# Convolution stage: fourth tile's taps redivided between the Scalar/Pool path and the Vector engine, with the scratch rotation, gain reloads, weight-rest placement and transpose order adjusted

A Trainium2 kernel in raw Bass, reviewed for correctness before it was run.

## The reference

~~~python
import math
import jax, jax.numpy as jnp
from jax import lax
import numpy as np
D_MODEL = 1024
BATCH = 1
SEQ = 256
DEPTH = 2
N_MIXERS = 2
N_CONV_LAYERS = (DEPTH + 1) // 2
N_ATTN_LAYERS = DEPTH // 2
D_FF = 2816
CONV_WIDTH = 31
DIFF_HEAD_DIM = 64
N_DIFF_HEADS = D_MODEL // (2 * DIFF_HEAD_DIM)
Q_BLOCK = 128
EPS = 1e-6
kernel_name = "hybrid_conformer_conv_diff_attn_macaron"
def _rmsnorm(x, g):
    xf = x.astype(jnp.float32)
    y = xf * lax.rsqrt(jnp.mean(xf * xf, axis=-1, keepdims=True) + EPS)
    return (y * g.astype(jnp.float32)).astype(x.dtype)
def _layernorm(x, g, b):
    xf = x.astype(jnp.float32)
    mu = jnp.mean(xf, axis=-1, keepdims=True)
    var = jnp.mean(jnp.square(xf - mu), axis=-1, keepdims=True)
    y = (xf - mu) * lax.rsqrt(var + EPS)
    return (y * g.astype(jnp.float32) + b.astype(jnp.float32)).astype(x.dtype)
def _swiglu_ffn(h, w_in, w_out):
    gu = h @ w_in
    gate, up = jnp.split(gu, 2, axis=-1)
    return (jax.nn.silu(gate) * up) @ w_out
def _conformer_conv(h, w_in, b_in, dw, dw_b, ln_g, ln_b, w_out, b_out):
    ab = h @ w_in + b_in
    a, b = jnp.split(ab, 2, axis=-1)
    u = a * jax.nn.sigmoid(b)
    u = lax.conv_general_dilated(
        u, dw[:, None, :].astype(u.dtype), window_strides=(1,),
        padding=[(CONV_WIDTH - 1, 0)],
        dimension_numbers=("NWC", "WIO", "NWC"),
        feature_group_count=D_MODEL) + dw_b
    u = _layernorm(u, ln_g, ln_b)
    u = jax.nn.silu(u)
    return u @ w_out + b_out
def _diff_attention(h, w_qkv, q_norm, k_norm, lq1, lk1, lq2, lk2, subln_g, w_out, layer_idx):
    B, S, _ = h.shape
    H, d = N_DIFF_HEADS, DIFF_HEAD_DIM
    lambda_init = 0.8 - 0.6 * math.exp(-0.3 * layer_idx)
    qkv = h @ w_qkv
    q, k, v = jnp.split(qkv, 3, axis=-1)
    q = _rmsnorm(q.reshape(B, S, H, 2, d), q_norm)
    k = _rmsnorm(k.reshape(B, S, H, 2, d), k_norm)
    v = v.reshape(B, S, H, 2 * d)
    q = jnp.transpose(q, (0, 2, 3, 1, 4)) * (1.0 / math.sqrt(d))
    k = jnp.transpose(k, (0, 2, 3, 1, 4))
    v = jnp.transpose(v, (0, 2, 1, 3))
    lam = (jnp.exp(jnp.sum(lq1.astype(jnp.float32) * lk1.astype(jnp.float32)))
           - jnp.exp(jnp.sum(lq2.astype(jnp.float32) * lk2.astype(jnp.float32)))
           + lambda_init)
    slopes = jnp.exp2(-8.0 * jnp.arange(1, H + 1, dtype=jnp.float32) / H)
    n_blk = S // Q_BLOCK
    q_blocks = jnp.moveaxis(q.reshape(B, H, 2, n_blk, Q_BLOCK, d), 3, 0)
    k_pos = jnp.arange(S)
    def block(args):
        qb, bi = args
        s = jnp.einsum("bhcqd,bhckd->bhcqk", qb, k).astype(jnp.float32)
        q_pos = bi * Q_BLOCK + jnp.arange(Q_BLOCK)
        dist = (q_pos[:, None] - k_pos[None, :]).astype(jnp.float32)
        bias = -slopes[:, None, None] * jnp.abs(dist)[None]
        s = jnp.where((dist >= 0)[None, None, None], s + bias[None, :, None], -jnp.inf)
        p = jax.nn.softmax(s, axis=-1)
        a = p[:, :, 0] - lam * p[:, :, 1]
        return jnp.einsum("bhqk,bhke->bhqe", a.astype(v.dtype), v)
    o = lax.map(block, (q_blocks, jnp.arange(n_blk)))
    o = jnp.transpose(o, (1, 0, 3, 2, 4)).reshape(B, S, H, 2 * d)
    o = _rmsnorm(o, subln_g) * (1.0 - lambda_init)
    return o.reshape(B, S, H * 2 * d) @ w_out
def setup_inputs(seed: int = 0) -> dict:
    key = jax.random.key(seed)
    ks = jax.random.split(key, 24)
    D, F, W, H, d = D_MODEL, D_FF, CONV_WIDTH, N_DIFF_HEADS, DIFF_HEAD_DIM
    NC, NA = N_CONV_LAYERS, N_ATTN_LAYERS
    nrm = lambda k, shape, s: jax.random.normal(k, shape, jnp.float32) * s
    gain = lambda k, shape: 1.0 + nrm(k, shape, 0.02)
    return {
        "x": nrm(ks[0], (BATCH, SEQ, D), 1.0),
        "ffn_norm": gain(ks[1], (DEPTH, 2, D)),
        "ffn_w_in": nrm(ks[2], (DEPTH, 2, D, 2 * F), D ** -0.5),
        "ffn_w_out": nrm(ks[3], (DEPTH, 2, F, D), F ** -0.5),
        "mix_norm": gain(ks[4], (DEPTH, D)),
        "conv_w_in": nrm(ks[5], (NC, D, 2 * D), D ** -0.5),
        "conv_b_in": nrm(ks[6], (NC, 2 * D), 0.02),
        "conv_dw": nrm(ks[7], (NC, W, D), W ** -0.5),
        "conv_dw_b": nrm(ks[8], (NC, D), 0.02),
        "conv_ln_g": gain(ks[9], (NC, D)),
        "conv_ln_b": nrm(ks[10], (NC, D), 0.02),
        "conv_w_out": nrm(ks[11], (NC, D, D), D ** -0.5),
        "conv_b_out": nrm(ks[12], (NC, D), 0.02),
        "attn_w_qkv": nrm(ks[13], (NA, D, 3 * D), D ** -0.5),
        "attn_q_norm": gain(ks[14], (NA, d)),
        "attn_k_norm": gain(ks[15], (NA, d)),
        "attn_lq1": nrm(ks[16], (NA, d), 0.1),
        "attn_lk1": nrm(ks[17], (NA, d), 0.1),
        "attn_lq2": nrm(ks[18], (NA, d), 0.1),
        "attn_lk2": nrm(ks[19], (NA, d), 0.1),
        "attn_subln_g": gain(ks[20], (NA, 2 * d)),
        "attn_w_out": nrm(ks[21], (NA, D, D), D ** -0.5),
    }
def reference(x, ffn_norm, ffn_w_in, ffn_w_out, mix_norm,
              conv_w_in, conv_b_in, conv_dw, conv_dw_b, conv_ln_g, conv_ln_b, conv_w_out, conv_b_out,
              attn_w_qkv, attn_q_norm, attn_k_norm, attn_lq1, attn_lk1, attn_lq2, attn_lk2,
              attn_subln_g, attn_w_out):
    for i in range(DEPTH):
        x = x + 0.5 * _swiglu_ffn(_rmsnorm(x, ffn_norm[i, 0]), ffn_w_in[i, 0], ffn_w_out[i, 0])
        h = _rmsnorm(x, mix_norm[i])
        j = i // N_MIXERS
        if i % N_MIXERS == 0:
            m = _conformer_conv(h, conv_w_in[j], conv_b_in[j], conv_dw[j], conv_dw_b[j],
                                conv_ln_g[j], conv_ln_b[j], conv_w_out[j], conv_b_out[j])
        else:
            m = _diff_attention(h, attn_w_qkv[j], attn_q_norm[j], attn_k_norm[j],
                                attn_lq1[j], attn_lk1[j], attn_lq2[j], attn_lk2[j],
                                attn_subln_g[j], attn_w_out[j], i)
        x = x + m
        x = x + 0.5 * _swiglu_ffn(_rmsnorm(x, ffn_norm[i, 1]), ffn_w_in[i, 1], ffn_w_out[i, 1])
    return x
_drawn_inputs = setup_inputs
def setup_inputs(seed=0):
    import zlib
    import numpy as np
    out = dict(_drawn_inputs(seed))
    spreads = {}
    factors = {'ffn_norm': 3.373,
     'mix_norm': 2.917,
     'conv_b_in': 3.73,
     'conv_ln_g': 3.484,
     'conv_ln_b': 3.742,
     'attn_q_norm': 7.459,
     'attn_k_norm': 7.827,
     'attn_subln_g': 6.488}
    for name, (base, spread) in spreads.items():
        noise = np.random.default_rng([zlib.crc32(name.encode()), seed]).standard_normal(out[name].shape)
        drawn = base * np.exp(spread * noise) if base else spread * noise
        out[name] = __import__('jax').numpy.asarray(drawn.astype(out[name].dtype))
    for name, factor in factors.items():
        out[name] = (out[name] * factor).astype(out[name].dtype)
    return out
~~~

## The kernel before

This version passed the check below.

Parts that the change does not touch are left out, as marked.

~~~python
import math
from contextlib import ExitStack
import numpy as np
import concourse.bass as bass
from concourse import mybir
ALU = mybir.AluOpType
ACT = mybir.ActivationFunctionType
F32 = mybir.dt.float32
F32R = mybir.dt.float32r
AX_X = mybir.AxisListType.X
P = 128
D = 1024
T = 256
TT = T // P
KT = D // P
F = 2816
W = 31
PAD = W - 1
H = 8
DH = 64
EPS = 1e-6
DEPTH = 2
LAMBDA_INIT = 0.8 - 0.6 * math.exp(-0.3 * 1)
HUGE = 3e38
FAR = 1e36
CH = 256
FCH = F // CH
BANK = 512
UNIT = 2048
HALF = UNIT // 2
RAW = 3
RING = 6
AHEAD = 4
PIECED = 3
WARM = 10
XT_PIECES = [1, 2, 4, 8]
FIRST_CHUNKS = 3
MIX = 7552
VK = 5
DVE_TILES = 4
MORE = 10
MORE_PAIRS = MORE // 2
PAIRS = MORE_PAIRS - (-W // 2)
ROWS = W + 3
PC = 64
GROUPS = (D - VK * P) // PC
SHIFTS = 16
LAG = SHIFTS - 1
HALVES = 2 * GROUPS
HALF_COLS = SHIFTS * PC
DIAG_RING = 4
STAGES = [("ffn", 0, 0, FCH), ("conv", 0, 0, 2 * D // BANK), ("ffn", 0, 1, FCH),
          ("ffn", 1, 0, FCH), ("attn", 1, 0, 3 * D // BANK), ("ffn", 1, 1, FCH)]
SECOND = {"ffn": FCH, "conv": KT // 2, "attn": KT // 2}
UNIT0, CHUNK0, OUT0, FFN0 = [], [], [], []
_u = _c = _o = _f = 0
for _kind, _, _, _chunks in STAGES:
    UNIT0.append(_u)
    CHUNK0.append(_c)
    OUT0.append(_o)
    FFN0.append(_f)
    _u += 2 * _chunks + SECOND[_kind]
    _c += _chunks
    _o += _chunks if _kind != "attn" else 0
    _f += _kind == "ffn"
UNITS = _u
CONV, ATTN = 1, 4
OUT_GROUPS = [(0, 4), (4, 2), (6, 2)]
POWERS = [("turn", 0, 0), ("turn", 1, 0), ("ln", 0, 0), ("turn", 2, 0), ("turn", 3, 0), ("turn", 4, 0)] \
    + [("qk", m, t) for m in range(4) for t in range(TT)] \
    + [("out", g, t) for g in range(len(OUT_GROUPS)) for t in range(TT)] + [("turn", 5, 0)]
POWER_AT = {key: n for n, key in enumerate(POWERS)}
QKV_BLOCKS = [0, 4, 1, 5, 2, 6, 8, 9, 3, 7, 10, 11]
Q_AND_K = [0, 1, 2, 4]
VALUES = [3, 5]
PAIR = 2
GROUP = 4
TURNOVER = 14
SC_SLOTS = 3
AT_SLOTS = 8
STEPS = H * TT
AT_CHUNK = [7, 16, 23]
LATE = 12
DVE_TAPS = DVE_TILES * W - MORE
TAPS_DONE = [DVE_TAPS - 2 * LATE - 3, DVE_TAPS - 2 * LATE - 2, DVE_TAPS - 1, DVE_TAPS]
POOL_RESTS = (5, 10)
def trunk(nc, x, ffn_norm, mix_norm, conv_b_in, conv_b_out,
          attn_q_norm, attn_k_norm, attn_lq1, attn_lk1, attn_lq2, attn_lk2, attn_subln_g,
          shape_ident, x_turned, shape_dist, conv_table, conv_diags, conv_row, units, out):
    with ExitStack() as ctx:
        def sb(name, shape, dt=F32):
            return ctx.enter_context(nc.sbuf_tensor(name, shape, dt))
        def sem(name):
            return ctx.enter_context(nc.semaphore(name))
        raw = [sb(f"raw{i}", [P, UNIT]) for i in range(RAW)]
        w_hi = [sb(f"w_hi{i}", [P, UNIT], F32R) for i in range(RING)]
        w_lo = [sb(f"w_lo{i}", [P, UNIT], F32R) for i in range(RING)]
        xs = sb("xs", [P, TT, D])
        xg = sb("xg", [P, TT, D])
        gain = sb("gain", [P, 2, D])
        a_hi = sb("a_hi", [P, KT, T], F32R)
        a_lo = sb("a_lo", [P, KT, T], F32R)
        h_hi = sb("h_hi", [P, 2, 2, T], F32R)
        h_lo = sb("h_lo", [P, 2, 2, T], F32R)
        hs = sb("hs", [P, 2, TT, CH])
# ... lines 106 to 116 left out
        acc = ctx.enter_context(nc.psum_tensor("acc", [P, 4, BANK], F32))
        pg = ctx.enter_context(nc.psum_tensor("pg", [P, 2, BANK], F32))
        pt = ctx.enter_context(nc.psum_tensor("pt", [P, 2, BANK], F32))
# ... lines 120 to 216 left out
        diag_loaded_again = [sem(f"diag_loaded_again{i}") for i in range(DIAG_RING)]
        diag_used = sem("diag_used")
        ones_set = sem("ones_set")
        row_loaded = sem("row_loaded")
# ... lines 221 to 225 left out
        u_placed = sem("u_placed")
        tap_done = sem("tap_done")
        product_done = sem("product_done")
        pair_summed = sem("pair_summed")
        c_turned = sem("c_turned")
        ln_b_set = sem("ln_b_set")
        ln_done = [sem(f"ln_done{j}") for j in range(KT // 2)]
# ... lines 233 to 248 left out
        pr_done = sem("pr_done")
        p_turned = sem("p_turned")
        p_placed = sem("p_placed")
        o_done = sem("o_done")
        osq_done = sem("osq_done")
        on_done = sem("on_done")
        on_turned = sem("on_turned")
        o_hi_done = sem("o_hi_done")
        o_lo_done = sem("o_lo_done")
        block = ctx.enter_context(nc.Block())
        def by_tensor(s, c):
            return c == FCH - 1 or s == 0 and c < FIRST_CHUNKS
        def out_factors(of, g, t):
            h0, count = OUT_GROUPS[g]
            return of[:, t, h0:h0 + count]
        def out_heads(of, g):
            h0, count = OUT_GROUPS[g]
            return of[:, h0 % GROUP * P:(h0 % GROUP + count) * P]
        def by_parity(j):
            return (pg, pt)[j // 2][:, j % 2, :].rearrange("p (i n) -> p i n", i=2)
        def gates(c, t):
            return pt[:, c % 2, t * CH:(t + 1) * CH]
        places = [gain[:, n // 2, n % 2 * 2 * T:(n % 2 + 1) * 2 * T] for n in range(4)] + [sil.rearrange("p t n -> p (t n)")]
        more_sum, pair_sum = places[0], places[1]
        more = more_sum[:, 0:T]
        def pair_at(p):
            if p < MORE_PAIRS:
                return places[p]
            q = p - MORE_PAIRS
            return places[2 + (q - 1) % 3] if q else pair_sum
        def pair_free(p):
            if p < MORE_PAIRS:
                return 0
            return p - 4 if p < MORE_PAIRS + 4 else p - 3
        def pair_delays(p):
            if p < MORE_PAIRS:
                return DVE_TILES - 1, range(2 * p, 2 * p + 2), 2 * p + 2
            q = p - MORE_PAIRS
            return DVE_TILES, range(2 * q, min(2 * q + 2, W)), MORE + min(2 * q + 2, W)
        def norm_turn(kt):
            if kt < 2:
                return acc[:, 2 + kt, 0:T]
            return (pg[:, 1, :], pt[:, 0, :], pt[:, 1, :])[kt // 2 - 1][:, kt % 2 * T:(kt % 2 + 1) * T]
        @block.sync
        def _(sp):
            def load(n):
                if n >= RAW:
                    sp.wait_ge(lo_done, 2 * (n - RAW + 1))
                sp.dma_start(raw[n % RAW][:, :], units[n]).then_inc(raw_ready[n % RAW], 16)
            def load_diags(h):
                sp.wait_ge(diag_used, h - DIAG_RING + 1)
                sp.dma_start(diags[:, h % DIAG_RING, :], conv_diags[h]).then_inc(diag_loaded_again[h % DIAG_RING], 16)
            def load_quarter(n, k):
                cols = slice(k * BANK, (k + 1) * BANK)
                sp.dma_start(raw[n][:, cols], units[n][:, cols]).then_inc(quarter_ready[n][k], 16)
# ... lines 304 to 321 left out
            for n in range(PIECED, UNITS):
# ... lines 323 to 327 left out
                if n == UNIT0[CONV] + 12:
                    for h in range(DIAG_RING, HALVES):
                        load_diags(h)
            for half in range(2):
# ... lines 332 to 337 left out
        def _(pool):
            gains = [ffn_norm[0, 0], mix_norm[0], ffn_norm[0, 1], ffn_norm[1, 0], mix_norm[1], ffn_norm[1, 1]]
            def load_gain(n):
                pool.dma_start(gain[:, n % 2, :], gains[n].partition_broadcast(P)).then_inc(gain_loaded[n % 2], 16)
            def load_diags(h):
                pool.dma_start(diags[:, h, :], conv_diags[h]).then_inc(diag_loaded[h], 16)
            def rest_half(n, half):
                pool.wait_ge(hi_done, 2 * n + half + 1)
                cols = slice(half * HALF, (half + 1) * HALF)
                nc.gpsimd.tensor_tensor(w_lo[n % RING][:, cols], raw[n % RAW][:, cols],
                                        w_hi[n % RING][:, cols].bitcast(F32), ALU.subtract).then_inc(lo_done, 1)
            def rests(n):
                pool.wait_ge(lo_done, 2 * n)
                for half in range(2):
                    rest_half(n, half)
            def sum_pair(p):
                to = more_sum if p < MORE_PAIRS else pair_sum
                _, delays, products = pair_delays(p)
                n = len(delays) * T
                pool.wait_ge(product_done, products)
                if p > 1:
                    pool.wait_ge(pair_summed, p - 1)
                nc.gpsimd.tensor_tensor(to[:, 0:n], to[:, 0:n], pair_at(p)[:, 0:n], ALU.add).then_inc(pair_summed, 1)
            def fold(dst, src, summed):
                pool.wait_ge(pair_summed, summed)
                nc.gpsimd.tensor_tensor(dst, src[:, 0:T], src[:, T:2 * T], ALU.add).then_inc(pair_summed, 1)
            def set_bias(h):
                if h >= 2:
                    pool.wait_ge(mx_done, 2 * h - 2)
                nc.gpsimd.tensor_scalar(bias[:, h % 2, :], dist, -2.0 ** (-8.0 * (h + 1) / H), None, ALU.mult).then_inc(bias_set, 1)
            nc.gpsimd.memset(up[:, :, 0:PAD], 0.0).then_inc(pad_zero, 1)
            nc.gpsimd.memset(up2[:, :, 0:LAG], 0.0).then_inc(pad_zero, 1)
            nc.gpsimd.memset(exponent[:, :], -0.5).then_inc(exponent_set, 1)
            nc.gpsimd.memset(ones[:, :], 1.0).then_inc(ones_set, 1)
            pool.wait_ge(exponent_set, 1)
            for n, (kind, a, t) in enumerate(POWERS):
                src, dst = {"turn": lambda: (msq[:, a, :], rstd[:, a, :]), "ln": lambda: (ln_v, ln_r),
                            "qk": lambda: (grp[:, t, :], grr[:, t, :]),
                            "out": lambda: (out_factors(gro, a, t), out_factors(grro, a, t))}[kind]()
                if kind == "qk" and a == t == 0:
                    pool.wait_ge(chunk_out, 2 * OUT0[ATTN])
                    pool.wait_ge(dist_loaded, 16)
                    set_bias(0)
                    set_bias(1)
                if kind == "turn" and a == CONV:
                    for half in range(2):
                        pool.wait_ge(turned, 4 * (CONV - 1) + 2 * half + 2)
                        cols = slice(half * BANK, (half + 1) * BANK)
                        pool.dma_start(b_in[:, :, cols], conv_b_in[0].rearrange("(g n) -> g n", g=2)[:, cols]
                                       .partition_broadcast(P)).then_inc(bin_loaded[half], 16)
                pool.wait_ge(mean_done, n + 1)
                nc.gpsimd.tensor_tensor(dst, src, exponent[:, 0:src.shape[-1]], ALU.pow).then_inc(power_done, 1)
                if kind == "qk" and t == 1:
                    for h in ([2], [3], [4, 5, 6, 7], [])[a]:
                        set_bias(h)
                if kind == "turn" and a == 0:
                    pool.wait_ge(hi_done, 2 * 8)
                    load_gain(1)
                    pool.dma_start(dist[:, :], shape_dist).then_inc(dist_loaded, 16)
                    pool.dma_start(table, conv_table).then_inc(table_loaded, 16)
                    pool.dma_start(b_out, conv_b_out[0].partition_broadcast(P)).then_inc(b_out_loaded, 16)
                if kind == "turn" and CONV < a < 4:
                    pool.wait_ge(xg_ready, 4 * a)
                    load_gain(a + 2)
                if kind == "turn" and a == 0:
                    for h in range(DIAG_RING):
                        pool.wait_ge(hi_done, 2 * (12 + 2 * h))
                        load_diags(h)
                if kind == "turn" and a == CONV:
                    pool.dma_start(row, conv_row).then_inc(row_loaded, 16)
                    for w in range(*POOL_RESTS):
                        rests(UNIT0[CONV] + w)
                    for p in range(1, MORE_PAIRS):
                        sum_pair(p)
                    fold(more, more_sum, MORE_PAIRS - 1)
                    for p in range(MORE_PAIRS + 1, PAIRS):
                        sum_pair(p)
                    fold(cv[:, DVE_TILES, :], pair_sum, PAIRS - 1)
                    pool.wait_ge(pair_summed, PAIRS)
                    load_gain(a + 1)
                    load_gain(a + 2)
                    rests(UNIT0[CONV] + POOL_RESTS[1])
                if kind == "turn" and a == CONV + 1:
                    pool.wait_ge(x_ready, 4 * (CONV + 1))
                    with nc.allow_non_contiguous_dma(reason="per-feature vectors, once"):
                        for c in range(2):
                            for b, v in enumerate((attn_q_norm, attn_k_norm)):
                                pool.dma_start(gq[c * DH:(c + 1) * DH, b:b + 1],
                                               v[0].rearrange("(d a) -> d a", a=1)).then_inc(at_loaded, 16)
                        pool.dma_start(gs, attn_subln_g[0].rearrange("(d a) -> d a", a=1)).then_inc(at_loaded, 16)
                    for b, v in enumerate((attn_lq1, attn_lk1, attn_lq2, attn_lk2)):
                        pool.dma_start(lam4[:, b, :], v[0].partition_broadcast(P)).then_inc(at_loaded, 16)
        @block.tensor
        def _(pe):
            def unit_ready(n, i=0):
                pe.wait_ge(lo_done, 2 * (n + 1) + i * 2 * RING)
            def products(dst, stat_hi, stat_lo, moves, first, last, begins, ends=None, rests=None):
                for j, (m_hi, _) in enumerate(moves):
                    mm = pe.matmul(dst[j], stat_hi, m_hi, start=first, stop=False)
                    if begins and j == 0:
                        mm.then_inc(unit_begun, 1)
                for j, (_, m_lo) in enumerate(moves):
                    pe.matmul(dst[j], stat_hi, m_lo, start=False, stop=False)
                if rests is not None:
                    pe.wait_ge(s_lo_done, rests)
# ... lines 443 to 446 left out
            def first_unit(n, part, banks, hooks={}, i=0, norm=None):
# ... lines 448 to 453 left out
                for j, (k, t) in enumerate(pieces):
# ... lines 455 to 465 left out
                    end = kt == KT - 1
                    products([banks[t]], a_hi[:, kt, tok], a_lo[:, kt, tok], [(hi[:, cols], lo[:, cols])],
                             kt == 0, end, j == 0, chunk_done if end else None)
            def early_unit(n, banks):
# ... lines 470 to 489 left out
            def second_unit(s, n, left, first, last, hooks={}, i=0, by_tile=False, rests=None):
                unit_ready(n, i)
                hi, lo = w_hi[n % RING], w_lo[n % RING]
                def part(k, t, halves, end, begins):
                    s_hi, s_lo = left(k)
                    tok = slice(t * P, (t + 1) * P)
                    moves = [(hi[:, k * D + h * BANK:k * D + (h + 1) * BANK],
                              lo[:, k * D + h * BANK:k * D + (h + 1) * BANK]) for h in halves]
                    products([acc[:, 2 * t + h, :] for h in halves], s_hi[:, tok], s_lo[:, tok], moves,
                             first and k == 0, end, begins, acc_done if end else None,
                             rests + k if rests is not None and t == 0 else None)
# ... lines 501 to 515 left out
            def turn(r, half, t):
# ... lines 517 to 521 left out
                mm.then_inc(turned, 1)
            def warm_up(count):
                for _ in range(count):
                    pe.matmul(pg[:, 0, :], h_hi[:, 0, 0, 0:P], h_hi[:, 0, :, :].rearrange("p k n -> p (k n)"),
                              start=True, stop=True)
# ... lines 527 to 571 left out
            def conv(s):
                u, c0 = UNIT0[s], CHUNK0[s]
                chunks = STAGES[s][3]
                def turn_u(c):
                    pe.wait_ge(chunk_out, 2 * (c0 + c + 1))
# ... lines 577 to 582 left out
                    mm.then_inc(u_turned, 1)
                for c in range(chunks):
                    banks = [(acc if c % 2 else pg)[:, t, :] for t in range(TT)]
                    if c >= 2:
# ... lines 587 to 599 left out
                def taps(g):
                    pe.wait_ge(u_placed, VK + g // 2 + 1)
                    for h in (2 * g, 2 * g + 1):
# ... lines 603 to 606 left out
                        for i in range(SHIFTS // 2):
                            b = h % 2 * (SHIFTS // 2) + i
                            mm = pe.matmul(sums(VK + g // 2)[:, :, g % 2 * PC:(g % 2 + 1) * PC], up2[:, g, LAG - b:LAG - b + P],
                                           diags[:, h % DIAG_RING, i * P:(i + 1) * P], start=False, stop=b == SHIFTS - 1 and g in (1, GROUPS - 1))
                        mm.then_inc(diag_used, 1)
                def turn_tile(k):
                    if k < DVE_TILES:
                        pe.wait_ge(tap_done, TAPS_DONE[k | 1])
                    else:
                        pe.wait_ge(pair_summed, PAIRS)
                    for i in range(2):
                        mm = pe.transpose(by_parity(k // 2)[:, i, k % 2 * P:(k % 2 + 1) * P],
                                          cv[:, k, :].rearrange("p (m i) -> p i m", i=2)[:, i, :], ident)
                    return mm
                pe.wait_ge(pad_zero, 2)
                pe.wait_ge(ones_set, 1)
                biases(VK, VK + 1)
                taps(0)
                turn_u(chunks - 1)
                taps(1)
                biases(VK + 1, KT)
                for g in range(2, 5):
                    taps(g)
                turn_tile(0)
                turn_tile(1).then_inc(c_turned, 1)
                turn_tile(4).then_inc(c_turned, 1)
                taps(5)
                def keep_warm(count):
                    spare = w_hi[(u + 2 * chunks) % RING]
                    for _ in range(count):
                        pe.matmul(acc[:, 1, :], spare[:, 0:P], spare[:, 0:BANK], start=True, stop=True)
                unit_ready(u + 2 * chunks)
                keep_warm(3)
                turn_tile(2)
                turn_tile(3).then_inc(c_turned, 1)
                def norm_back(j):
                    pe.wait_ge(ln_done[j], 2)
                    for k in range(2):
                        for i in range(2):
                            mm = pe.transpose(norm_turn(2 * j + k)[:, i * P:(i + 1) * P],
                                              xg[:, i, (2 * j + k) * P:(2 * j + k + 1) * P], ident)
                    mm.then_inc(n_turned, 1)
                keep_warm(13)
                norm_back(0)
                norm_back(1)
                keep_warm(1)
                for w in range(KT // 2 - 1):
                    hooks = {0: lambda w=w: pe.wait_ge(s_hi_done, 2 * w + 1),
                             1 if w == 0 else 2: lambda w=w: pe.wait_ge(s_hi_done, 2 * w + 2)}
                    if w == 0:
                        hooks[2] = lambda: pe.wait_ge(act_done, 2)
                        hooks[3] = lambda: norm_back(2)
                    if w == 1:
                        hooks[1] = lambda: norm_back(3)
                    second_unit(s, u + 2 * chunks + w, a_left(w), w == 0, False, hooks, by_tile=w == 0, rests=2 * w + 1)
                pe.wait_ge(s_lo_done, KT)
                second_unit(s, u + 2 * chunks + KT // 2 - 1, a_left(KT // 2 - 1), False, True)
            def attn(s):
                u = UNIT0[s]
# ... lines 666 to 754 left out
            warm_up(WARM)
            for s, (kind, _, _, _) in enumerate(STAGES):
                {"ffn": ffn, "conv": conv, "attn": attn}[kind](s)
        @block.scalar
        def _(act):
# ... lines 760 to 861 left out
            def conv(s):
                u, c0 = UNIT0[s], CHUNK0[s]
                chunks = STAGES[s][3]
                def place(c):
                    act.wait_ge(u_turned, c + 1)
                    for k in (2 * c, 2 * c + 1):
# ... lines 868 to 875 left out
                        mm.then_inc(u_placed, 1)
                def sigmoids(c):
                    for t in range(TT):
                        act.wait_ge(ab_done, 2 * c + t + 1)
                        nc.scalar.activation(gates(c, t), ab[:, t, CH:2 * CH], ACT.Sigmoid).then_inc(sig_done, 1)
                def products(p0, p1):
                    for p in range(p0, p1):
                        k, delays, _ = pair_delays(p)
                        if p in (0, MORE_PAIRS):
                            act.wait_ge(u_placed, k + 1)
                        if pair_free(p):
                            act.wait_ge(pair_summed, pair_free(p))
                        for j in delays:
                            dst, src, weight = pair_at(p)[:, j % 2 * T:(j % 2 + 1) * T], up[:, k, j:j + T], chan[:, k, j:j + 1]
                            if j == 0:
                                mm = nc.scalar.activation(dst, src, ACT.Identity, bias=chan[:, k, W:W + 1], scale=weight)
                            else:
                                mm = nc.scalar.activation(dst, src, ACT.Copy, scale=weight)
                            mm.then_inc(product_done, 1)
                act.wait_ge(table_loaded, 16)
                enter(s)
                for c in range(chunks):
                    if c:
                        tick(u + 2 * c, 0, lambda: place(c - 1))
                    if c == chunks - 1:
                        products(MORE_PAIRS, MORE_PAIRS + 4)
                    tick(u + 2 * c + 1)
                    if c == chunks - 2:
                        products(0, MORE_PAIRS)
                    if c < chunks - 1:
                        sigmoids(c)
                products(MORE_PAIRS + 4, MORE_PAIRS + 6)
                sigmoids(chunks - 1)
                products(MORE_PAIRS + 6, MORE_PAIRS + 8)
                place(chunks - 1)
                products(MORE_PAIRS + 8, MORE_PAIRS + 14)
                round_half(u + 2 * chunks + AHEAD, 0)
                products(MORE_PAIRS + 14, PAIRS)
                round_half(u + 2 * chunks + AHEAD, 1)
                nc.scalar.activation(warm, chan[:, 0, 0:1], ACT.Silu)
                act.wait_ge(power_done, POWER_AT["ln", 0, 0] + 1)
                act.wait_ge(ln_b_set, 1)
                for i in range(2):
                    nc.scalar.activation(xg[:, i, T:2 * T], by_parity(1)[:, i, :], ACT.Identity,
                                         bias=ln_b[:, i:i + 1], scale=ln_r[:, i:i + 1]).then_inc(ln_done[1], 1)
                def silu(kt):
                    if kt % 2 == 0:
                        act.wait_ge(n_turned, kt // 2 + 1)
                    for dst, done in ((a_hi, s_hi_done), (cv, act_done)):
                        nc.scalar.activation(dst[:, kt, :].rearrange("p (m i) -> p i m", i=2),
                                             norm_turn(kt).rearrange("p (i m) -> p i m", i=2),
                                             ACT.Silu, bias=chan[:, kt, W + 2:W + 3], scale=chan[:, kt, W + 1:W + 2]).then_inc(done, 1)
                for kt in range(KT):
                    silu(kt)
                for w in range(1, 4):
                    tick(u + 2 * chunks + w)
            def attn(s):
                u, c0 = UNIT0[s], CHUNK0[s]
                def take(c, t):
                    act.wait_ge(chunk_done, 2 * (c0 + c) + t + 1)
                    src = acc[:, 2 + t, :] if c % 2 else pg[:, t, :]
                    if c in VALUES:
                        nc.scalar.activation(vv[:, t, VALUES.index(c) * BANK:(VALUES.index(c) + 1) * BANK], src, ACT.Copy,
# ... lines 939 to 975 left out
                def squares(g, t):
                    h0, count = OUT_GROUPS[g]
                    act.wait_ge(o_placed, TT * (h0 + count - 1) + t + 1)
                    if g == 0:
                        act.wait_ge(mean_done, POWER_AT["qk", 3, t] + 1)
                    nc.scalar.activation(out_heads(xg[:, 1, t * BANK:(t + 1) * BANK], g), out_heads(o_sb[:, t, :], g),
                                         ACT.Square).then_inc(osq_done, 1)
                def round_o(g, t):
                    h0, count = OUT_GROUPS[g]
                    act.wait_ge(on_turned, TT * g + t + 1)
                    nc.scalar.activation(a_hi[:, h0:h0 + count, t * P:(t + 1) * P],
                                         pt[:, t, 0:count * P].rearrange("p (k n) -> p k n", k=count), ACT.Copy,
                                         scale=gs).then_inc(o_hi_done, 1)
                enter(s)
# ... lines 990 to 1099 left out
                round_o(2, 1)
            for s, (kind, _, _, _) in enumerate(STAGES):
                {"ffn": ffn, "conv": conv, "attn": attn}[kind](s)
        @block.vector
        def _(dve):
# ... lines 1105 to 1242 left out
            def conv(s):
                u, c0 = UNIT0[s], CHUNK0[s]
                chunks = STAGES[s][3]
                def glu(c, j0, j1):
                    src = acc if c % 2 else pg
# ... lines 1248 to 1261 left out
                def tap(k, j):
                    if k == DVE_TILES - 1 and j == MORE:
                        dve.wait_ge(u_placed, k + 1)
                        dve.wait_ge(pair_summed, MORE_PAIRS)
                        mm = nc.vector.scalar_tensor_tensor(out=dve_sum(k, j), in0=up[:, k, j:j + T], scalar=chan[:, k, j:j + 1],
                                                            in1=more, op0=ALU.mult, op1=ALU.add)
# ... lines 1268 to 1271 left out
                    else:
                        dve.wait_ge(tap_done, tapped[k])
                        mm = nc.vector.scalar_tensor_tensor(out=dve_sum(k, j), in0=up[:, k, j:j + T], scalar=chan[:, k, j:j + 1],
                                                            in1=dve_sum(k, j - 1), op0=ALU.mult, op1=ALU.add)
                    mm.then_inc(tap_done, 1)
                    tapped[VK] += 1
                    tapped[k] = tapped[VK]
                def both(j0, j1):
                    for j in range(j0, j1):
                        tap(0, j)
                        tap(1, j)
                        if j >= LATE:
                            tap(2, j - LATE)
                        if j >= LATE + MORE:
                            tap(3, j - LATE)
                tapped = [0] * (VK + 1)
                dve.wait_ge(pad_zero, 2)
                dve.wait_ge(table_loaded, 16)
                power_ready("turn", s, 0)
                glu(0, 0, 0)
                both(0, AT_CHUNK[0])
                glu(1, AT_CHUNK[0], AT_CHUNK[0] + 1)
                both(AT_CHUNK[0] + 1, AT_CHUNK[1])
                glu(2, 0, 0)
                both(AT_CHUNK[1], AT_CHUNK[2])
                glu(3, AT_CHUNK[2], AT_CHUNK[2] + 1)
                both(AT_CHUNK[2] + 1, W)
                for j in range(W - LATE, W):
                    tap(2, j)
                    tap(3, j)
                assert tapped[:DVE_TILES] == TAPS_DONE
                def stats(j):
                    for i in range(2):
                        mm = nc.vector.bn_stats(bn[:, i, j, :], by_parity(j)[:, i, :])
                    return mm
                for j, turned_of, count in ((0, c_turned, 1), (2, c_turned, 2), (3, diag_used, HALVES), (1, c_turned, 3)):
                    dve.wait_ge(turned_of, count)
                    mm = stats(j)
                link(mm)
                for i in range(2):
                    mm = nc.vector.bn_aggr(mv[:, i, :], bn[:, i, :, :])
                link(mm)
                nc.vector.tensor_scalar(ln_v, mv[:, :, 1], EPS, None, ALU.add).then_inc(mean_done, 1)
                power_ready("ln", 0, 0)
                nc.vector.scalar_tensor_tensor(out=ln_b, in0=mv[:, :, 0], scalar=-1.0, in1=ln_r,
                                               op0=ALU.mult, op1=ALU.mult).then_inc(ln_b_set, 1)
                def norm(j):
                    for i in range(2):
                        nc.vector.tensor_scalar(xg[:, i, j * T:(j + 1) * T], by_parity(j)[:, i, :], mv[:, i, 0:1],
                                                ln_r[:, i:i + 1], ALU.subtract, ALU.mult).then_inc(ln_done[j], 1)
                def rest(kt):
                    dve.wait_ge(s_hi_done, kt + 1)
                    dve.wait_ge(act_done, kt + 1)
                    nc.vector.tensor_tensor(a_lo[:, kt, :], cv[:, kt, :], a_hi[:, kt, :].bitcast(F32),
                                            ALU.subtract).then_inc(s_lo_done, 1)
                norm(0)
                norm(2)
                rest(0)
                rest(1)
                norm(3)
                for kt in range(2, KT):
                    rest(kt)
                    if kt < 4:
                        dve.wait_ge(lo_done, 2 * (u + POOL_RESTS[1] + 1))
                        rest_half(u + 7 + AHEAD, kt % 2)
                dve.wait_ge(b_out_loaded, 16)
                for t in range(TT):
                    mm = nc.vector.tensor_tensor(xs[:, t, :], xs[:, t, :], b_out, ALU.add)
                link(mm)
                for w in range(3):
                    tick(u + 2 * chunks + w)
            def attn(s):
                u = UNIT0[s]
                def lambdas():
                    dve.wait_ge(at_loaded, 16 * 9)
                    link(nc.vector.tensor_scalar(gq[:, 0:1], gq[:, 0:1], DH ** -0.5, None, ALU.mult))
                    for a in range(2):
                        link(nc.vector.tensor_tensor(lprod, lam4[:, 2 * a, :], lam4[:, 2 * a + 1, :], ALU.mult))
                        mm = nc.vector.reduce_sum(lsum[:, a:a + 1], lprod, AX_X)
                        if a == 0:
                            link(mm)
                    mm.then_inc(lam_sum, 1)
                def groups(src, t, n):
                    return src[:, t, :].rearrange("p (g d) -> p g d", d=n)
                def halves(a):
                    return xg[:, a, :].rearrange("p (t n) -> p t n", t=TT)
# ... lines 1358 to 1399 left out
                def rest_o(g, t):
                    h0, count = OUT_GROUPS[g]
                    dve.wait_ge(o_hi_done, TT * g + t + 1)
                    dst = (slice(None), slice(h0, h0 + count), slice(t * P, (t + 1) * P))
                    nc.vector.scalar_tensor_tensor(out=a_lo[dst], in0=pt[:, t, 0:count * P].rearrange("p (k n) -> p k n", k=count),
                                                   scalar=gs, in1=a_hi[dst].bitcast(F32), op0=ALU.mult,
                                                   op1=ALU.subtract).then_inc(o_lo_done, 1)
# ... lines 1407 to 1499 left out
                rest_half(u + 18, 1)
            for s, (kind, _, _, _) in enumerate(STAGES):
                enter(s, 0.5 if s and STAGES[s - 1][0] == "ffn" else 1.0)
                {"ffn": ffn, "conv": conv, "attn": attn}[kind](s)
            for half in range(2):
                for t in range(TT):
                    update(len(STAGES), half, t, 0.5)
NAMES = ["x", "ffn_norm", "mix_norm", "conv_b_in", "conv_b_out", "attn_q_norm", "attn_k_norm", "attn_lq1",
         "attn_lk1", "attn_lq2", "attn_lk2", "attn_subln_g"]
def weight_units(ffn_w_in, ffn_w_out, conv_w_in, conv_w_out, attn_w_qkv, attn_w_out):
# ... lines 1510 to 1516 left out
    out = np.empty((UNITS, P, UNIT), np.float32)
    for s, (kind, layer, which, chunks) in enumerate(STAGES):
        u = UNIT0[s]
        if kind == "ffn":
            first, second = halves(ffn_w_in[layer, which]), pairs(ffn_w_out[layer, which])
            out[u:u + 2] = first[0]
            out[u + 2:u + 32:3], out[u + 3:u + 32:3] = first[1:, 0], first[1:, 1]
            out[u + 4:u + 32:3], out[u + 32] = second[:-1], second[-1]
        else:
            first = halves(conv_w_in[0]) if kind == "conv" else banks(attn_w_qkv[0])
            out[u:u + 2 * chunks] = first.reshape(-1, P, UNIT)
            out[u + 2 * chunks:u + 2 * chunks + KT // 2] = pairs(conv_w_out[0] if kind == "conv" else attn_w_out[0])
    return out
def conv_layouts(dw, dw_b, ln_g, ln_b):
# ... lines 1531 to 1537 left out
    for q in range(W):
        spread[:, 0, c, q, c] = taps[q]
        spread[:, 1, c, q + 1, c] = taps[q]
    spread = spread.reshape(GROUPS, P, 2, HALF_COLS).transpose(0, 2, 1, 3).reshape(HALVES, P, HALF_COLS)
    return np.ascontiguousarray(table), np.ascontiguousarray(spread), np.ascontiguousarray(row)
def kernel(**inputs):
# ... lines 1544 to 1547 left out
    for name in NAMES:
        a = np.ascontiguousarray(inputs[name])
        arrays[f"in_{name}"] = a
        args.append(nc.dram_tensor(f"in_{name}", a.shape, mybir.dt.from_np(a.dtype), kind="ExternalInput").ap())
# ... lines 1552 to 1555 left out
    for name, a in (("in_ident", np.eye(P, dtype=np.float32)), ("in_x_turned", x_turned),
                    ("in_dist", np.where(away < 0, FAR, away).astype(np.float32))):
        arrays[name] = a
        args.append(nc.dram_tensor(name, a.shape, F32, kind="ExternalInput").ap())
    table, spread, row = conv_layouts(*(np.asarray(inputs[n])[0] for n in ("conv_dw", "conv_dw_b", "conv_ln_g", "conv_ln_b")))
    for name, a in (("in_conv_table", table), ("in_conv_diags", spread), ("in_conv_row", row)):
        arrays[name] = a
        args.append(nc.dram_tensor(name, a.shape, mybir.dt.from_np(a.dtype), kind="ExternalInput").ap())
# ... lines 1564 to 1566 left out
    args.append(nc.dram_tensor("in_units", a.shape, F32, kind="ExternalInput").ap())
    y = nc.dram_tensor("out_y", (1, T, D), F32, kind="ExternalOutput").ap()
# ... lines 1569 to 1571 left out
~~~

## The change

The change moves four more taps of channel tile 3 from the Vector engine to the Scalar engine's products and Pool's pair sums, so `MORE` goes from 10 to 14 and there are 23 pairs. The five scratch places are rotated under a new formula to fit the longer list, and the gain reload now also waits for the Vector taps. Pool's rest of unit `u + 10` moves behind the layer-norm power. Tile 4's transpose moves behind the last tap group, so neither holds up the statistics.

~~~diff
--- before.py
+++ after.py
@@ -37,9 +37,9 @@
 FIRST_CHUNKS = 3
 MIX = 7552
 VK = 5
 DVE_TILES = 4
-MORE = 10
+MORE = 14
 MORE_PAIRS = MORE // 2
 PAIRS = MORE_PAIRS - (-W // 2)
 ROWS = W + 3
 PC = 64
@@ -78,9 +78,9 @@
 TURNOVER = 14
 SC_SLOTS = 3
 AT_SLOTS = 8
 STEPS = H * TT
-AT_CHUNK = [7, 16, 23]
+AT_CHUNK = [7, 16, 24]
 LATE = 12
 DVE_TAPS = DVE_TILES * W - MORE
 TAPS_DONE = [DVE_TAPS - 2 * LATE - 3, DVE_TAPS - 2 * LATE - 2, DVE_TAPS - 1, DVE_TAPS]
 POOL_RESTS = (5, 10)
@@ -268,17 +268,16 @@
             return (pg, pt)[j // 2][:, j % 2, :].rearrange("p (i n) -> p i n", i=2)
         def gates(c, t):
             return pt[:, c % 2, t * CH:(t + 1) * CH]
         places = [gain[:, n // 2, n % 2 * 2 * T:(n % 2 + 1) * 2 * T] for n in range(4)] + [sil.rearrange("p t n -> p (t n)")]
-        more_sum, pair_sum = places[0], places[1]
+        more_sum, pair_sum = places[0], places[1 + (MORE_PAIRS - 1) % 4]
         more = more_sum[:, 0:T]
         def pair_at(p):
-            if p < MORE_PAIRS:
-                return places[p]
-            q = p - MORE_PAIRS
-            return places[2 + (q - 1) % 3] if q else pair_sum
+            if p <= MORE_PAIRS + 3:
+                return places[1 + (p - 1) % 4] if p else more_sum
+            return pair_at(p - 3)
         def pair_free(p):
-            if p < MORE_PAIRS:
+            if p < 5:
                 return 0
             return p - 4 if p < MORE_PAIRS + 4 else p - 3
         def pair_delays(p):
             if p < MORE_PAIRS:
@@ -413,10 +412,12 @@
                     for p in range(MORE_PAIRS + 1, PAIRS):
                         sum_pair(p)
                     fold(cv[:, DVE_TILES, :], pair_sum, PAIRS - 1)
                     pool.wait_ge(pair_summed, PAIRS)
+                    pool.wait_ge(tap_done, TAPS_DONE[1])
                     load_gain(a + 1)
                     load_gain(a + 2)
+                if kind == "ln":
                     rests(UNIT0[CONV] + POOL_RESTS[1])
                 if kind == "turn" and a == CONV + 1:
                     pool.wait_ge(x_ready, 4 * (CONV + 1))
                     with nc.allow_non_contiguous_dma(reason="per-feature vectors, once"):
@@ -628,16 +629,16 @@
                 for g in range(2, 5):
                     taps(g)
                 turn_tile(0)
                 turn_tile(1).then_inc(c_turned, 1)
-                turn_tile(4).then_inc(c_turned, 1)
                 taps(5)
                 def keep_warm(count):
                     spare = w_hi[(u + 2 * chunks) % RING]
                     for _ in range(count):
                         pe.matmul(acc[:, 1, :], spare[:, 0:P], spare[:, 0:BANK], start=True, stop=True)
                 unit_ready(u + 2 * chunks)
-                keep_warm(3)
+                turn_tile(4).then_inc(c_turned, 1)
+                keep_warm(2)
                 turn_tile(2)
                 turn_tile(3).then_inc(c_turned, 1)
                 def norm_back(j):
                     pe.wait_ge(ln_done[j], 2)
@@ -897,22 +898,23 @@
                 for c in range(chunks):
                     if c:
                         tick(u + 2 * c, 0, lambda: place(c - 1))
                     if c == chunks - 1:
-                        products(MORE_PAIRS, MORE_PAIRS + 4)
+                        products(5, MORE_PAIRS + 2)
                     tick(u + 2 * c + 1)
                     if c == chunks - 2:
-                        products(0, MORE_PAIRS)
+                        products(0, 5)
                     if c < chunks - 1:
                         sigmoids(c)
+                products(MORE_PAIRS + 2, MORE_PAIRS + 4)
+                sigmoids(chunks - 1)
                 products(MORE_PAIRS + 4, MORE_PAIRS + 6)
-                sigmoids(chunks - 1)
-                products(MORE_PAIRS + 6, MORE_PAIRS + 8)
                 place(chunks - 1)
-                products(MORE_PAIRS + 8, MORE_PAIRS + 14)
+                products(MORE_PAIRS + 6, MORE_PAIRS + 12)
                 round_half(u + 2 * chunks + AHEAD, 0)
-                products(MORE_PAIRS + 14, PAIRS)
+                products(MORE_PAIRS + 12, MORE_PAIRS + 15)
                 round_half(u + 2 * chunks + AHEAD, 1)
+                products(MORE_PAIRS + 15, PAIRS)
                 nc.scalar.activation(warm, chan[:, 0, 0:1], ACT.Silu)
                 act.wait_ge(power_done, POWER_AT["ln", 0, 0] + 1)
                 act.wait_ge(ln_b_set, 1)
                 for i in range(2):
@@ -1303,9 +1305,9 @@
                 def stats(j):
                     for i in range(2):
                         mm = nc.vector.bn_stats(bn[:, i, j, :], by_parity(j)[:, i, :])
                     return mm
-                for j, turned_of, count in ((0, c_turned, 1), (2, c_turned, 2), (3, diag_used, HALVES), (1, c_turned, 3)):
+                for j, turned_of, count in ((0, c_turned, 1), (3, diag_used, HALVES), (2, c_turned, 2), (1, c_turned, 3)):
                     dve.wait_ge(turned_of, count)
                     mm = stats(j)
                 link(mm)
                 for i in range(2):
@@ -1330,9 +1332,9 @@
                 rest(1)
                 norm(3)
                 for kt in range(2, KT):
                     rest(kt)
-                    if kt < 4:
+                    if kt in (4, 5):
                         dve.wait_ge(lo_done, 2 * (u + POOL_RESTS[1] + 1))
                         rest_half(u + 7 + AHEAD, kt % 2)
                 dve.wait_ge(b_out_loaded, 16)
                 for t in range(TT):
~~~

## The check

The check is the build for the chip, then a run in the instruction-level simulator with its race detector on. The run must end, and the outputs must be finite and agree with the reference within bounds. The ways it can end:

A. it passes
B. a data race: two accesses to the same memory (SBUF, PSUM or DRAM) that nothing orders, a PSUM bank conflict among them
C. a semaphore race: a wait that different increments can meet, or an increment or clear that is not ordered with a wait and can change what the wait sees
D. deadlock or hang: instructions wait on each other for ever, whether the build finds the cycle, the simulator stops, or the run times out
E. NaN or inf turns up in an output or on the way
F. wrong values: finite, but they differ from the reference by more than the check allows
G. a read of memory that was never written or still holds another tile's data, or an access out of bounds
H. the build refuses the kernel: no space, an operand or instruction that the hardware rules do not allow, or a check of the builder such as low-precision accumulation
I. the chip stops the program with an error

## The review, before the run

Numbers used: `MORE_PAIRS` = 7, `PAIRS` = 23, `DVE_TAPS` = 110, `TAPS_DONE` = [83, 84, 109, 110], `HALVES` = 12, and u = `UNIT0[CONV]`.

**Tap counts.** In `both`, j = 0..11 gives 24 taps, j = 12..25 gives 42, and j = 26..30 gives 20, so 86. The tail adds 24, for 110. The j = 30 trip produces taps 83 to 86, so tiles 0 and 1 end at 83 and 84, and the tail ends at 109 and 110. The assertion holds. `AT_CHUNK` still covers every j once: 16..23, then 24 inside `glu(3)`, then 25..30.

**Product coverage.** The Scalar engine issues pairs 0–4, 5–8, 9–10, 11–12, 13–18, 19–21 and 22, in order and without a gap. Pairs 0–6 are tile 3, delays 0–13. Pairs 7–22 are tile 4, delays 0–30. `product_done` targets are 2p+2, then 14+min(2q+2, 31), which match this order. Tile 4 is placed by `place(2)` before pair 7 is issued.

**Scratch rotation.** Pairs 0..10 use places 0,1,2,3,4,1,2,3,4,1,2. From pair 11 on, places 4,1,2 repeat.
- Pair 7 lands in place 3, which equals `places[1 + (MORE_PAIRS - 1) % 4]`, so `pair_sum` is correct and no later pair touches it.
- Pairs 5–10 wait for `pair_summed` p−4. Pair 5 reuses pair 1's place (sum 1), pair 7 reuses pair 3's (sum 3), and pair 10 reuses pair 6's (sum 6).
- The fold of `more` is increment 7, so sum 8 is increment 8. Pair 11 reuses pair 8's place and waits for p−3 = 8. Pair 12 waits for 9 and pair 13 for 10.
- Totals: six sums, a fold, fifteen sums and a fold make 23.

**Reuse of `more` (least trusted place).** `more` lies in `gain[:, 0, 0:256]`, which `load_gain(2)` overwrites. Tap (3, 14) now runs at j = 26, after `glu(3)`, so the old implicit order through the sigmoids is gone. The new `pool.wait_ge(tap_done, TAPS_DONE[1])` waits for 84. Tap (3, 14) is number 70, so its read precedes the DMA. Places 1–3 are covered by `pair_summed` reaching `PAIRS`. Place 4 (`sil`) is next written by the Scalar engine after it waits for the layer-norm power, which Pool issues after all sums.

**Deadlock over pairs.** Tap (3, 14) needs sum 7, hence products through pair 6. These need `place(2)`, hence `glu(2)` at j = 16, which is earlier on the Vector engine. The first eleven pairs come before `sigmoids(3)` and wait only on `u_placed` and Pool sums, which need no Vector tap after `glu(2)`. Pair 22 now follows `round_half(u+12, 1)`. Raw unit u+12 needs `lo_done` 2(u+10), which Pool reaches with `rests(u+9)` before summing.

**Moved rest of u+10.** It now follows the layer-norm power. Its waiters are SP's load of u+13, the tensor engine's unit u+10, and the Vector rest of u+11. None of these is needed to reach `mean_done` for that power; the remaining diagonals are queued at u+12. The Vector rests now sit at kt = 4 and 5, still halves 0 and 1, behind `lo_done` 2(u+11), so unit order is kept. They need only `norm_back(2)`, issued inside unit u+8.

**PSUM.** `by_parity(0..3)` are pg0, pg1, pt0 and pt1. Tile 5's accumulation in pt0 ends at `taps(1)`, before tile 4's transpose. `c_turned` is 1 after tile 1, 2 after tile 4 and 3 after tile 3. The Vector order 0, 3, 2, 1 waits for 1, `diag_used` 12, 2 and 3, which matches. The read of pt1 overlaps tensor writes to pt0, acc bank 1 or pg1 only. These are other banks, as the Trainium skill's "PSUM — Partial Sum Buffer" requires for engines running at once.

**Other.** Fewer `keep_warm` matmuls affect nothing read. `unit_ready(u + 8)` still precedes the read of `spare`. No shape or dtype changes, and only the fp32 summation order differs. The hidden `dve_sum` could alternate by parity of j, but 10 and 14 are both even.

Chances: A 90%, B 4%, C 1%, D 2%, E 0.5%, F 1.5%, G 0.5%, H 0.3%, I 0.2%.

Forecast: A.

## The result

The version passed the check. It also gave the right result on a Trainium2 chip.

## An earlier try

An earlier version of this change failed with a data race:

~~~text
RaceCondition: Single-core race (core 0)
WRITE(gain) without proper synchronization with prior op READ(gain) which is DVE instruction #338, but this WRITE is only synchronized with DVE instructions through #331. The current op is SDMA packets on SWDGE queue 0 (qPoolDynamic) engines 0,1,2,3,4,5,6,7,8,9,10,11,12,13,14,15 (#11 on engine 0).
Prior Instruction I-6097 : DVE TensorScalarPtr wait:S[pair_summed]>=7 out=[dt.float32@acc_set+1792:[[2048, 128], [1, 256]]] in=[dt.float32@mix_set+1896:[[7552, 128], [1, 256]], dt.float32@mix_set+5476:[[7552, 128], [1, 1]], dt.float32@gain_set:[[2048, 128], [1, 256]]] op0=AluOpType.mult reverse0=False op1=AluOpType.add reverse1=False apply_transpose=False is_tensor_scalar_addr=False is_scalar_tensor_tensor=True is_tensor_tensor_scan=False negate_second_output=False  update:S[tap_done]++1
Current Instruction I-533 :  PL DMACopy wait:S[pair_summed]>=23 out=[dt.float32@gain_set:[[2048, 128], [1, 1024]]] in=[dt.float32@in_ffn_norm_set+1024:[[0, 128], [1, 1024]]] queue=qPoolDynamic mode=Copy oob_is_err=True cce_op=AluOpType.bypass single_packet=False ant_dge_precooked=False  update:S[gain_loaded0]+=16
~~~

From that version to this one:

~~~diff
--- before.py
+++ after.py
@@ -407,20 +407,22 @@
                     for w in range(*POOL_RESTS):
                         rests(UNIT0[CONV] + w)
                     for p in range(1, MORE_PAIRS):
                         sum_pair(p)
                     fold(more, more_sum, MORE_PAIRS - 1)
                     for p in range(MORE_PAIRS + 1, PAIRS):
                         sum_pair(p)
                     fold(cv[:, DVE_TILES, :], pair_sum, PAIRS - 1)
                     pool.wait_ge(pair_summed, PAIRS)
+                    pool.wait_ge(tap_done, TAPS_DONE[1])
                     load_gain(a + 1)
                     load_gain(a + 2)
+                if kind == "ln":
                     rests(UNIT0[CONV] + POOL_RESTS[1])
                 if kind == "turn" and a == CONV + 1:
                     pool.wait_ge(x_ready, 4 * (CONV + 1))
                     with nc.allow_non_contiguous_dma(reason="per-feature vectors, once"):
                         for c in range(2):
                             for b, v in enumerate((attn_q_norm, attn_k_norm)):
                                 pool.dma_start(gq[c * DH:(c + 1) * DH, b:b + 1],
                                                v[0].rearrange("(d a) -> d a", a=1)).then_inc(at_loaded, 16)
                         pool.dma_start(gs, attn_subln_g[0].rearrange("(d a) -> d a", a=1)).then_inc(at_loaded, 16)
@@ -1325,19 +1327,19 @@
                     nc.vector.tensor_tensor(a_lo[:, kt, :], cv[:, kt, :], a_hi[:, kt, :].bitcast(F32),
                                             ALU.subtract).then_inc(s_lo_done, 1)
                 norm(0)
                 norm(2)
                 rest(0)
                 rest(1)
                 norm(3)
                 for kt in range(2, KT):
                     rest(kt)
-                    if kt < 4:
+                    if kt in (4, 5):
                         dve.wait_ge(lo_done, 2 * (u + POOL_RESTS[1] + 1))
                         rest_half(u + 7 + AHEAD, kt % 2)
                 dve.wait_ge(b_out_loaded, 16)
                 for t in range(TT):
                     mm = nc.vector.tensor_tensor(xs[:, t, :], xs[:, t, :], b_out, ALU.add)
                 link(mm)
                 for w in range(3):
                     tick(u + 2 * chunks + w)
             def attn(s):
~~~

## Which parts matter

Each of these was run through the same check:

- the change without its part at lines 41 to 41 (from `MORE = 10`) of the kernel before: passed the check
- the change without its part at lines 417 to 419 (from `load_gain(a + 1)`) of the kernel before: failed with a data race ("RaceCondition: Single-core race (core 0) / WRITE(gain) without proper synchronization with prior op READ(gain) which is DVE instruction #338, but this WRITE is only synchronized with DVE instructions through #331. The current op is SDMA packets on SWDGE queue 0 (qPoolDynamic) engines 0,1,2,3,4,5,6,7,8,9,10,11,12,13,14,15 (#11 on engine 0). / Prior Instruction I-6097 : DVE TensorScalarPtr wait:S[pair_summed]>=7 out=[dt.float32@acc_set+1792:[[2048, 128], [1, 256]]] in=[dt.float32@mix_set+1896:[[7552, 128], [1, 256]], dt.float32@mix_set+5476:[[7552, 128], [")
- the change without its part at lines 632 to 639 (from `turn_tile(4).then_inc(c_turned, 1)`) of the kernel before: passed the check

## Why

**The reload of `gain` is the decisive place.** `more` is `more_sum[:, 0:T]`, which lies in `places[0]`, so it is `gain[:, 0, 0:256]`. Pool fills it with `fold(more, more_sum, MORE_PAIRS - 1)`. The Vector engine reads it once, in tap (3, 14), after `dve.wait_ge(pair_summed, MORE_PAIRS)`, a wait for 7. `load_gain(a + 1)` with a = 1 then writes all of `gain[:, 0, :]`.

Before the change, `MORE` was 10. Tap (3, 10) ran in trip j = 22 of `both`, before `glu(3, AT_CHUNK[2], ...)` at j = 23. Later products depend on that `glu`, so `pair_summed` reaching `PAIRS` also covered the read.

With `MORE` = 14 and `AT_CHUNK[2]` = 24, tap (3, 14) runs in trip j = 26, after `glu(3)`. The last products still wait for `glu(3)`, but nothing they wait for includes trip 26.

The earlier try shows exactly this. The DMA waits only for `pair_summed` 23, is ordered with the Vector engine "through #331", and the read is #338. Trip 25 issues three taps and trip 26 issues tap (3, 14) as its fourth, which fits the distance of seven.

**The repair.** `pool.wait_ge(tap_done, TAPS_DONE[1])` waits for 84. Trips 0 to 11 give 24 taps and trips 12 to 25 give 42, so tap (3, 14) is number 70. A target below 70 would leave the read open (not run).

The run without this part failed with the same race, #338 against #331. That part also holds `if kind == "ln":`. The moved `rests` call comes after the DMA on Pool in either place, so it cannot order the DMA, and the wait is what matters. The two were not run apart.

**No cycle from the new wait.** In code order the Vector engine waits for increment 7 of `pair_summed` (the fold) at tap 70 and only later makes increments 70 to 84. Pool makes increment 7 of `pair_summed` well before its wait for 84. Pool therefore waits on Vector work whose own need from Pool has already been met.

**Scratch rotation.** Pair 7 lands in place 3, and `places[1 + (MORE_PAIRS - 1) % 4]` is also place 3. Leaving `pair_sum` at `places[1]` would have separated the accumulator from pair 7's products (not run).

Pair 11 reuses pair 8's place and waits for `pair_summed` 8. That is the sum of pair 8, because the fold took increment 7. The run with `MORE` = 10 and the rest of the change passed, so the new formula also serves five pairs.

**Moved rest of unit u+10.** Pool now makes it after the `ln` power. The last weight unit that the tensor engine waits for before that power, in the code shown, is `unit_ready(u + 2 * chunks)`, which is unit u+8. Pool's earlier loop over `range(*POOL_RESTS)` covers u+5 to u+9. The wait for unit u+10 comes after `norm_back(0)`, which itself follows the power. `kt in (4, 5)` still gives halves 0 and 1.

**Transpose order.** `c_turned` counts tile 1, tile 4, tile 3, and the statistics wait for 1, `diag_used` 12, 2, 3. The run without the tensor-engine part passed, so the new position of `turn_tile(4)` is not needed to pass the check.

**Not settled.** No run isolates the rotation at seven pairs, `AT_CHUNK`, the `kt` trips or the statistics order. The bodies of `glu` and `dve_sum` are left out, so the exact link that ordered #331 is not visible.

## On a chip

This version also gave the right result on a Trainium2 chip. One right run there does not show that every access is ordered; the ordering rests on the race detector's pass and on the waits in the code. Nothing shown says how often the race of the earlier try would have spoiled a chip run.

## The review in hindsight

The forecast was right. The deciding step was "Reuse of `more`". It found that tap (3, 14) had moved to j = 26, behind `glu(3)`, that the old order no longer reached it, and that the read is tap 70 against a wait for 84. The earlier try and the run without lines 417 to 419 show that this place races without the added wait, and the full version's pass shows no race left that the detector finds.

One detail is incomplete rather than wrong. The review puts the old order down to "the sigmoids". Between `glu(3)` and the last products there is a second link: `turn_u` waits for `chunk_out`, and `place(chunks - 1)` waits for `u_turned`. The tool's order through #331, directly before trip 25, fits a link from the end of `glu(3)`. The body of `glu` is left out, so which link carried it cannot be read off. The conclusion does not depend on it.

## What to carry to other kernels

When work moves between engines, look for buffer reuse that was safe only because a read happened to come before some other synchronised step. Here changing one count moved the read past `glu(3)`, and the semaphore that guarded the overwrite no longer covered it. Count the trip in which the last read now runs, then check that the overwriting DMA waits on a semaphore with a target that cannot be reached until that read is done.
